# A change to a kernel

A Trainium2 kernel in raw Bass for eight cores. Each change is traced through the code before it is run; then its result is given, and at the end why.

## The inputs

From the reference program:

~~~python
D_MODEL = 1024
BATCH = 8
SEQ = 2048
DEPTH = 2
DEC_BATCH = 128
DEC_SEQ = 4
PAST_LEN = 16384
PAGE_SIZE = 128
N_MIXERS = 2
N_RET_LAYERS = (DEPTH + 1) // 2
N_SWA_LAYERS = DEPTH // 2
RET_HEADS = 4
RET_DK = 256
RET_DV = 512
RET_CHUNK = 128
SWA_Q_HEADS = 16
SWA_KV_HEADS = 4
SWA_GROUP = SWA_Q_HEADS // SWA_KV_HEADS
SWA_HEAD_DIM = 64
WINDOW = 128
SWA_BLOCK = 128
ROPE_THETA = 10000.0
D_FF = -(-8 * D_MODEL // (3 * 256)) * 256
EPS = 1e-6
kernel_name = "retnet_swa_sink_hybrid_step"
F32 = jnp.float32
def setup_inputs(seed: int = 0) -> dict:
    key = jax.random.key(seed)
    ks = jax.random.split(key, 16)
    nrm = lambda k, shape, scale: jax.random.normal(k, shape, F32) * scale
    ret_in_w = 2 * RET_HEADS * RET_DK + 2 * RET_HEADS * RET_DV
    swa_in_w = (SWA_Q_HEADS + 2 * SWA_KV_HEADS) * SWA_HEAD_DIM
    buf = min(WINDOW, PAST_LEN)
    return {
        "x_prompt": nrm(ks[0], (BATCH, SEQ, D_MODEL), 1.0),
        "x_sample": nrm(ks[1], (DEC_BATCH, DEC_SEQ, D_MODEL), 1.0),
        "state_ret": nrm(ks[2], (N_RET_LAYERS, DEC_BATCH, RET_HEADS, RET_DK, RET_DV), 0.3),
        "cache_swa_k": nrm(ks[3], (N_SWA_LAYERS, DEC_BATCH, buf, SWA_KV_HEADS, SWA_HEAD_DIM), 1.0),
        "cache_swa_v": nrm(ks[4], (N_SWA_LAYERS, DEC_BATCH, buf, SWA_KV_HEADS, SWA_HEAD_DIM), 1.0),
        "norm_mix": 1.0 + nrm(ks[5], (DEPTH, D_MODEL), 0.02),
        "norm_ffn": 1.0 + nrm(ks[6], (DEPTH, D_MODEL), 0.02),
        "w_ret_in": nrm(ks[7], (N_RET_LAYERS, D_MODEL, ret_in_w), D_MODEL ** -0.5),
        "w_ret_out": nrm(ks[8], (N_RET_LAYERS, RET_HEADS * RET_DV, D_MODEL), (RET_HEADS * RET_DV) ** -0.5),
        "w_swa_in": nrm(ks[9], (N_SWA_LAYERS, D_MODEL, swa_in_w), D_MODEL ** -0.5),
        "w_swa_out": nrm(ks[10], (N_SWA_LAYERS, SWA_Q_HEADS * SWA_HEAD_DIM, D_MODEL), (SWA_Q_HEADS * SWA_HEAD_DIM) ** -0.5),
        "swa_q_norm": 1.0 + nrm(ks[11], (N_SWA_LAYERS, SWA_HEAD_DIM), 0.02),
        "swa_k_norm": 1.0 + nrm(ks[12], (N_SWA_LAYERS, SWA_HEAD_DIM), 0.02),
        "swa_sinks": nrm(ks[13], (N_SWA_LAYERS, SWA_Q_HEADS), 1.0),
        "w_ffn_in": nrm(ks[14], (DEPTH, D_MODEL, 2 * D_FF), D_MODEL ** -0.5),
        "w_ffn_out": nrm(ks[15], (DEPTH, D_FF, D_MODEL), D_FF ** -0.5),
    }
~~~

## The kernel

This version passes the check below. Parts that the changes do not touch are left out, as marked.

~~~python
from contextlib import ExitStack
import itertools
import numpy as np
import concourse.bass as bass
import concourse.mybir as mybir
from concourse.bass_utils import run_bass_kernel_spmd
F32 = mybir.dt.float32
BF16 = mybir.dt.bfloat16
AF = mybir.ActivationFunctionType
ALU = mybir.AluOpType
AX = mybir.AxisListType
ENGS = ("pe", "act", "dve", "pool", "sp")
D = 1024
SEQ = 2048
NT = 16
NS = 64
NB = 16
TS = 4
PAST = 16384
RH, RDK, RDV = 4, 256, 512
QH, KVH, HD = 16, 4, 64
DFF = 2816
NU = DFF // 128
EPS = 1e-6
TOKS = SEQ + NS
LOOK = {"pe": 48, "act": 32, "dve": 32, "pool": 24, "sp": 24}
WINDOW = {"pe": 4000, "act": 4000, "dve": 4000, "pool": 4000, "sp": 1500}
LAT = {"pe": 0.28, "act": 0.12, "dve": 0.12, "pool": 0.15, "sp": 0.1}
SAME = {"pe": 0.0, "act": 0.06, "dve": 0.06, "pool": 0.1, "sp": 0.0}
# ... lines 30 to 35 stand in the diff
                 "know", "prio", "nbytes")
    def __init__(self, eng, emit):
        self.eng = eng
        self.emit = emit
        self.deps = []
# ... lines 41 to 43 left out
        self.slot = None
# ... lines 45 to 50 left out
        self.tbl = None
# ... lines 52 to 60 left out
        self.vid = vid
# ... lines 62 to 71 left out
        self.vb = vb
        self.fn = fn
        self.shape = fn(0).shape
# ... lines 75 to 77 left out
    def rearrange(self, pat, **kw):
        f = self.fn
        return PV(self.vb, lambda b: f(b).rearrange(pat, **kw))
    def unsqueeze(self, d):
        f = self.fn
        return PV(self.vb, lambda b: f(b).unsqueeze(d))
    def broadcast_to(self, shp):
        f = self.fn
        return PV(self.vb, lambda b: f(b).broadcast_to(shp))
# ... lines 87 to 90 left out
class Prog:
# ... lines 92 to 95 left out
        self.readers = {}
# ... lines 97 to 103 left out
        self.region = 0
        self.bias = 0
# ... lines 106 to 130 left out
    def _track(self, op, reads, writes):
        deps = op.deps
        for k in reads:
            self._first_touch(k, deps)
# ... lines 135 to 141 stand in the diff
            if w is not None:
                deps.append(w)
            rs = self.readers.get(k)
            if rs:
# ... lines 146 to 148 left out
    def op(self, eng, emit, reads=(), writes=(), after=(), dur=0.3, tbl=None):
        o = Op(eng, emit)
        o.dur = dur
        o.tbl = tbl
# ... lines 153 to 166 left out
    def dma(self, eng, out, in_, slot, reads=(), writes=(), new_gen=True, after=(), **kw):
        def emit(e, out=out, in_=in_, kw=kw):
            return e.dma_start(out=out, in_=in_, **kw)
        o = Op(eng, emit)
        o.is_dma = True
        self.nseq += 1
        o.seq = self.nseq
        o.prio = self.nseq + self.bias
        nb = 4
        for d_ in out.shape:
            nb *= d_
        o.nbytes = nb
        o.idx = len(self.ops[eng])
        self.ops[eng].append(o)
        o.deps.extend(after)
        c = self.slot_cnt.get(slot, 0)
        if new_gen:
            o.pre_slot_wait = c
        o.slot = slot
        o.cnt = c + 1
        self.slot_cnt[slot] = c + 1
        self._track(o, reads, writes)
        return o
# ... lines 190 to 216 left out
    def schedule(self):
# ... lines 218 to 223 left out
        for o in sorted(allops, key=lambda x: x.seq):
# ... lines 225 to 234 left out
            for d in ds.values():
                succ[id(d)].append((o, o.is_dma and d.is_dma and d in extra and d not in o.deps and o.pre_slot_wait == 0))
# ... lines 237 to 258 left out
        place = {v.vid: i for i, v in enumerate(vbs)}
        oldest = [0]
# ... lines 261 to 275 left out
        def decide(e):
# ... lines 277 to 282 left out
            held = 1 << 60
            for v in pins:
                if v.phys is None:
                    held = v.vid
# ... lines 287 to 289 left out
            for p, sq, i in few:
# ... lines 291 to 293 left out
                r = ready[i]
                if e == "pe" and o.reg and any(regs[g] for g in regs if g < o.reg):
                    continue
# ... lines 297 to 303 stand in the diff
                        if mk not in slot_memo:
                            slot_memo[mk] = bank_slot(*mk)
                        t, b = slot_memo[mk]
                        if t is None:
# ... lines 308 to 312 left out
                st = max(now, r)
# ... lines 314 to 323 left out
        while done < total:
# ... lines 325 to 333 left out
            if pick is None:
                left = {e: len(cand[e]) for e in ENGS}
                print("oldest", oldest[0], vbs[oldest[0]].n)
                dn = set(id(x) for e2 in ENGS for x in order[e2])
# ... lines 338 to 401 left out
    def build(self, resched=True):
# ... lines 403 to 409 left out
        while moved:
            moved = False
            for e in ENGS:
                ops = self.ops[e]
                kn = known[e]
                while ptr[e] < len(ops):
# ... lines 416 to 439 left out
                    for k, v in sorted(need.items(), key=lambda kv: -(via[kv[0]].seq if kv[0] in via else 0)):
# ... lines 441 to 443 left out
                        o.waits.append((k, v))
# ... lines 445 to 526 left out
    tt = np.tile(np.arange(TS, dtype=np.float32), NB)
# ... lines 528 to 565 left out
class Builder:
    swa_blocks = NT
    dbg = frozenset()
# ... lines 569 to 573 left out
        self.P = Prog(nc)
        self.din = {}
        self.dout = {}
# ... lines 577 to 581 left out
        self.dout[name] = self.nc.dram_tensor(name, list(shape), F32, kind="ExternalOutput").ap()
# ... lines 583 to 589 left out
    def alloc(self, name, free_shape, dtype, at=None):
        esz = 2 if dtype == BF16 else 4
        n = int(np.prod(free_shape))
        size = (n * esz + 63) // 64 * 64
        if at is None:
            off = self._find(size)
        else:
            off = at
        assert off + size <= self.R_total, ("SBUF overflow", name, off, size, self.R_total)
        for (o2, s2) in self.live.values():
            assert off + size <= o2 or o2 + s2 <= off, ("overlap live", name)
        self.live[name] = (off, size)
        self.peak = max(getattr(self, "peak", 0), off + size)
        inh = []
        for (o2, s2, n2) in self.freed:
            if not (off + size <= o2 or o2 + s2 <= off):
                inh.extend(self.P.all_ops_of(n2))
        if inh:
            self.P.inherit[name] = inh
        assert name not in self.P.keys_of, ("buffer name reused", name)
        v = self.R[:, off // 4:(off + size) // 4]
        if dtype == BF16:
            v = v.bitcast(BF16)
        v = v[:, 0:n]
        if len(free_shape) == 2:
            v = v.rearrange("p (a b) -> p a b", a=free_shape[0])
        elif len(free_shape) == 3:
            v = v.rearrange("p (a b c) -> p a b c", a=free_shape[0], b=free_shape[1])
        elif len(free_shape) == 4:
            v = v.rearrange("p (a b c d) -> p a b c d", a=free_shape[0], b=free_shape[1], c=free_shape[2])
        return v
# ... lines 621 to 628 left out
    def free(self, *names):
        for name in names:
            off, size = self.live.pop(name)
            self.freed.append((off, size, name))
    @staticmethod
    def _fsz(ap):
        n = 1
        for d_ in ap.shape[1:]:
            n *= d_
        return n
    def mm(self, out, lhsT, rhs, start, stop, reads, writes):
        return self.P.op("pe", lambda e: e.matmul(real(out), lhsT=lhsT, rhs=rhs, start=start, stop=stop), reads, writes,
                         dur=max(0.029, self._fsz(out) * 0.000422))
    def tr(self, out, in_, ident, reads, writes):
        return self.P.op("pe", lambda e: e.transpose(out=real(out), in_=in_, identity=ident), reads, writes, dur=0.06)
    _TBL = {"Silu": "silu", "Sqrt": "sqrt", "Exp": "exp", "Ln": "exp"}
    def act(self, out, in_, func, reads, writes, **kw):
        tbl = self._TBL.get(getattr(func, "name", str(func)).split(".")[-1])
# ... lines 647 to 653 stand in the diff
        if op1 is None:
            return self.P.op(eng, lambda e: e.tensor_scalar(out=out, in0=real(in0), scalar1=s1, scalar2=None, op0=op0), reads, writes,
                             dur=self._vd(out, eng))
        return self.P.op(eng, lambda e: e.tensor_scalar(out=out, in0=real(in0), scalar1=s1, scalar2=s2, op0=op0, op1=op1), reads, writes,
                         dur=self._vd(out, eng))
    def stt(self, out, in0, scalar, in1, op0, op1, reads, writes, eng="dve"):
        return self.P.op(eng, lambda e: e.scalar_tensor_tensor(out=out, in0=real(in0), scalar=scalar, in1=real(in1), op0=op0, op1=op1), reads, writes,
                         dur=self._vd(out, eng))
    def cp(self, out, in_, reads, writes, eng="dve"):
        return self.P.op(eng, lambda e: e.tensor_copy(out=out, in_=real(in_)), reads, writes, dur=self._vd(out, eng))
    def recip(self, out, in_, reads, writes):
        return self.P.op("dve", lambda e: e.reciprocal(out=out, in_=real(in_)), reads, writes, dur=self._vd(out, "dve"))
    def memset(self, ap, val, writes, eng="dve"):
        return self.P.op(eng, lambda e: e.memset(ap, val), (), writes, dur=0.1 + self._fsz(ap) / 2000.0)
    def reduce(self, out, in_, op, reads, writes):
        return self.P.op("dve", lambda e: e.tensor_reduce(out=out, in_=in_, axis=AX.X, op=op), reads, writes,
                         dur=0.12 + self._fsz(in_) / 900.0)
    def init_psum(self):
        self.PS = self.P.psum("PS", [128, 8, 512], F32)
    def bank(self, n=1, pin=False):
        vid = len(self.P.vb_of)
        vb = VBank(vid, n, pin)
        self.P.vb_of[vid] = vb
        return (vb, 0), [("ps", vid, j) for j in range(n)]
    def psf(self, i, n=1):
        vb, j = i
        PS = self.PS
        return PV(vb, lambda b: PS[:, b + j:b + j + n, :].rearrange("p a b -> p (a b)"))
    def psb(self, i):
        vb, j = i
# ... lines 684 to 689 stand in the diff
    def plan_weights(self):
        d = self.din
# ... lines 692 to 697 left out
        only = self.only
# ... lines 699 to 726 left out
        for i, (name, shp, src) in enumerate(pieces):
# ... lines 728 to 742 left out
    def resolve_evictions(self):
        for op, name in self.evictions:
            key = ("W", name)
            w = self.P.last_w.get(key)
            rs = self.P.readers.get(key, [])
# ... lines 748 to 751 left out
    def norm_setup(self):
        P = self.P
        self.gainT = self.alloc("gainT", [4, 8], F32)
        srcs = [("norm_mix", 0), ("norm_ffn", 0), ("norm_mix", 1), ("norm_ffn", 1)]
        for i, (nm, l) in enumerate(srcs):
            P.dma("sp", self.gainT[:, i, :], self.din[nm][l:l + 1, :].rearrange("o (c p) -> p (o c)", p=128), slot="gT",
                  writes=["gainT"], new_gen=False, allow_slow_non_contiguous=True)
        self.hbs = [self.alloc(f"hb{i}", [D], BF16) for i in range(2)]
# ... lines 760 to 766 stand in the diff
            self.norm_cnt += 1
            self.norm_ctx[t] = i
            hb, hk = self.hbs[i], f"hb{i}"
            st = self.nst[:, i, :]
# ... lines 771 to 784 stand in the diff
            bi, bk = self.bank()
            pb = self.psb(bi).rearrange("p (a b) -> p a b", a=8)
            for c in range(8):
                self.tr(pb[:, c, 0:n], hb[0:n, c * 128:(c + 1) * 128], self.ident[0:n, 0:n], [hk, "ident"], bk)
            self.tt(self.HT[:, :, t * 128:t * 128 + n], pb[:, :, 0:n], self.gainT[:, gi, :].unsqueeze(2).broadcast_to([128, 8, n]), ALU.mult,
                    bk + ["gainT"], [("HT", t)])
    def retention(self, next_norm):
        P = self.P
# ... lines 793 to 795 left out
        A = self.alloc
# ... lines 797 to 805 left out
        ta = A("ta", [512], F32); tb = A("tb", [512], F32)
# ... lines 807 to 809 left out
        gated = A("gated", [512], BF16); oTg = A("oTg", [4, 128], BF16)
# ... lines 811 to 821 left out
        HT, X, ident = self.HT, self.X, self.ident
# ... lines 823 to 825 left out
        def rope(ps_i, keys, n, tok0, out, outkey, scale):
            x1 = self.psf(ps_i)[:, 0:n]; x2 = self.psf((ps_i[0], ps_i[1] + 1))[:, 0:n]
            cs = rcos[:, tok0:tok0 + n]; sn = rsin[:, tok0:tok0 + n]
# ... lines 829 to 835 left out
        def proj_fm(wname, n, tok0, htkeys):
            bi, bk = self.bank(2)
# ... lines 838 to 843 left out
        def proj_tm(wname, n, tok0, htkeys):
            bi, bk = self.bank(1)
            w = self.W[wname]
            for dc in range(8):
                self.mm(self.psf(bi)[0:n, :], HT[:, dc, tok0:tok0 + n], w[:, dc, :], dc == 0, dc == 7,
                        [self.wkey[wname]] + htkeys, bk)
            return bi, bk
        def gn_elem(n, o_bank, o_keys, sgbuf, sgkey):
# ... lines 852 to 860 stand in the diff
            ti, tk = self.bank()
            pb = self.psb(ti).rearrange("p (a b) -> p a b", a=8)
            for ec in range(4):
                self.tr(pb[:, ec, 0:n], gated[0:n, ec * 128:(ec + 1) * 128], ident[0:n, 0:n], ["gated", "ident"], tk)
            self.act(oTg[:, :, 0:n], pb[:, 0:4, 0:n], AF.Copy, tk, ["oTg"])
        def gn_out(h, n, xt):
            yi, yk = self.bank(2)
# ... lines 868 to 880 left out
        for h in range(RH):
# ... lines 882 to 889 left out
            bi, bk = proj_fm(f"rq{h}", NS, SEQ, st_keys)
            rope(bi, bk, NS, SEQ, qr_s, "qr_s", 1.0)
            bi, bk = proj_fm(f"rk{h}", NS, SEQ, st_keys)
# ... lines 893 to 1002 left out
            gn_out(h, NS, NT)
        self.free("rcos", "rsin", "decT", "qrow", "kcol", "sdec", "rowmask", "qr0", "qr1", "kr0", "kr1", "qd0", "qd1", "ta", "tb",
                  "vc0", "vc1", "sg4", "sTm0", "sTm1", "ktok0", "ktok1", "gated", "oTg", "Sf", "Sb", "rst", "qr_s", "kr_s", "qd_s",
                  "v_s", "sg_s", "ktok_s", "sTm_s", "qpad0", "qpad1", "kpad0", "kpad1", "S0_0", "S0_1", "S0b")
# ... lines 1007 to 1015 stand in the diff
        uidx = 0
        for gi, G in enumerate(FFN_GROUPS):
            wg, wu, wo = self.W[f"fg{l}_{gi}"], self.W[f"fu{l}_{gi}"], self.W[f"fo{l}_{gi}"]
            kg, ku, ko = self.wkey[f"fg{l}_{gi}"], self.wkey[f"fu{l}_{gi}"], self.wkey[f"fo{l}_{gi}"]
            for si, (tok0, n, htk) in enumerate(tiles):
                ab = aT[si % 2]; abk = f"aT{t}{si % 2}"
# ... lines 1022 to 1036 left out
                for tt_ in range((n + 127) // 128):
                    m = min(128, n - tt_ * 128)
                    xt = (tok0 // 128 + tt_) if tok0 < SEQ else NT
                    yi, yk = self.bank(2)
# ... lines 1041 to 1048 left out
                    if last and gi == ng - 1:
                        if xt < NT:
                            P.dma("sp", self.dout["yp"][xt * 128:(xt + 1) * 128, :], xv, slot="yo", reads=[("X", xt)], new_gen=False)
                        else:
# ... lines 1053 to 1073 stand in the diff
                for g_ in range(2):
                    hd = 4 * hk_ + 2 * g_ + hf
                    col = hk_ * 4 + hf * 2 + g_
# ... lines 1077 to 1152 stand in the diff
            def vdst(ps, bk):
                self.act(vb[:, :, 0:64], ps[:, 256:512].rearrange("p (a b) -> p a b", a=4), AF.Copy, bk, [vbk])
                if n_ == NT - 1:
# ... lines 1156 to 1261 stand in the diff
        P.dma("sp", vs_out[:, 0:124, :], cv[:, 4:128, :], slot="vso")
        self.free("vf", "vaug0", "vaug1", "vaug2", "qT0", "qT1", "kTd0", "kTd1", "kTd2", "pT0", "pT1", "o_n", "oT", "dn")
        vfs = A("vfs", [256], F32); vdn = A("vdn", [4, 2, 64], BF16)
        qT_s = A("qT_s", [8, NS], BF16); kTd_s = A("kTd_s", [4, NS], BF16)
        pn = A("pn", [16, NS], BF16)
# ... lines 1267 to 1291 stand in the diff
            for hk_ in range(4):
                self.mm(self.psf((si[0], si[1] + hf))[0:NS, hk_ * 128:(hk_ + 1) * 128], kTd_s[hf * 64:(hf + 1) * 64, hk_, :],
                        qT_s[hf * 64:(hf + 1) * 64, 2 * hk_:2 * hk_ + 2, :], True, True, ["kTd_s", "qT_s"], [sk_[hf]])
        for hk_ in range(4):
# ... lines 1296 to 1307 left out
        for hk_ in range(4):
# ... lines 1309 to 1315 left out
        for b in range(NB):
# ... lines 1317 to 1336 left out
            for hf in range(2):
                self.act(pc4[:, :, hf, :], self.psf((si[0], si[1] + hf))[:, 0:32].rearrange("p (k x) -> p k x", k=4), AF.Exp, [sk_[hf]], [pck],
                         scale=HD ** -0.5)
# ... lines 1340 to 1347 left out
        for hk_ in range(4):
# ... lines 1349 to 1353 left out
        for hk_ in range(4):
# ... lines 1355 to 1359 left out
        for hf2 in range(2):
            yi, yk = self.bank(2)
            for hf in range(2):
                idx = 0
                for hk_ in range(4):
                    for g_ in range(2):
                        cch = 2 * hk_ + g_
                        lh = o_sn[hf * 64:(hf + 1) * 64, hk_ * 4 + hf * 2 + g_, :]
                        self.mm(self.psf((yi[0], yi[1] + hf))[0:NS, :], lh, wso[hf * 64:(hf + 1) * 64, cch, hf2 * 512:(hf2 + 1) * 512],
                                idx == 0, idx == 7, ["o_sn", kso], [yk[hf]])
                        idx += 1
            xh = xv[:, hf2 * 512:(hf2 + 1) * 512]
# ... lines 1372 to 1379 stand in the diff
        P = self.P
        inp, outp = self.inp, self.outp
        inp("xp", [SEQ, D]); inp("xs", [NS, D]); inp("state", [NB, RH, RDK, RDV]); inp("ck", [NB, 128, 256]); inp("cv", [NB, 128, 256])
        inp("norm_mix", [2, D]); inp("norm_ffn", [2, D])
# ... lines 1384 to 1390 left out
        st = self.stage
        if isinstance(st, (set, frozenset, tuple, list)):
            self.only = set(st)
        else:
            self.only = set(["ret", "ffn0", "swa", "ffn1"][:min(int(st), 4)])
        self.init_mem(R_F32)
        self.init_psum()
        self.X = self.alloc("Xbuf", [NT + 1, D], F32)
# ... lines 1399 to 1406 stand in the diff
        self.nmask = self.alloc("nmask", [NS], BF16)
        self.rcos = self.alloc("rcos", [TOKS], BF16)
        self.rsin = self.alloc("rsin", [TOKS], BF16)
# ... lines 1410 to 1417 left out
        for t in range(NT):
            xl.append(P.dma("sp", self.X[:, t, :], self.din["xp"][t * 128:(t + 1) * 128, :], slot=("x", t), writes=[("X", t)],
                            after=([xl[t - 4]] if t >= 4 else [])))
# ... lines 1421 to 1427 stand in the diff
        else:
            self.free("rcos", "rsin")
            for t in allt:
                self.norm_tile(1, t)
# ... lines 1432 to 1436 left out
        if "ffn0" in only:
            self.ffn(0, last=False, next_norm=nn(2))
        else:
# ... lines 1440 to 1447 stand in the diff
        if "ffn1" in only:
            self.ffn(1, last=True)
# ... lines 1450 to 1483 left out
    rs = res.results
# ... lines 1485 to 1493 left out
~~~

## The check

Each version is built for the chip and then run in the instruction-level simulator with its race detector on. The run must end, and the outputs must be finite and agree with the reference within bounds. A version can fail by a data race, a semaphore race, a deadlock, NaN or inf, wrong values, a read of memory that it has not written, or a refusal by the build. The simulator fills memory that was never written with NaN and refuses most reads of bytes that still belong to an earlier tile.

## Change 1, to the kernel above

~~~diff
--- before.py
+++ after.py
@@ -30,6 +30,7 @@
 TBL_PEN = 120
 EPS_T = 0.05
 RESERVE = 2
+AHEAD = 12
 DMA_RATE = 190e3
 class Op:
     __slots__ = ("eng", "emit", "deps", "idx", "sig", "sigcnt", "slot", "cnt", "is_dma", "waits", "pre_slot_wait", "seq", "dur", "tbl", "reg", "vbs", "fin",
@@ -135,7 +136,10 @@
             w = self.last_w.get(k)
             if w is not None:
                 deps.append(w)
-            self.readers.setdefault(k, []).append(op)
+            rs = self.readers.setdefault(k, [])
+            if isinstance(k, tuple) and k[0] == "ps":
+                deps.extend(q for q in rs if q.eng != op.eng)
+            rs.append(op)
         for k in writes:
             self._first_touch(k, deps)
             w = self.last_w.get(k)
@@ -297,7 +301,7 @@
                 bad = False
                 for vb in o.vbs:
                     if vb.phys is None:
-                        if vb.vid > held:
+                        if vb.vid > held or place.get(vb.vid, 0) > oldest[0] + AHEAD:
                             bad = True
                             break
                         mk = (vb.n, place.get(vb.vid, -1) == oldest[0])
@@ -647,7 +651,7 @@
         return self.P.op("act", lambda e: e.activation(out=real(out), in_=real(in_), func=func, **kw), reads, writes,
                          dur=(0.38 if "accum_out" in kw else 0.19) + self._fsz(out) * 0.000833, tbl=tbl)
     def _vd(self, out, eng):
-        return 0.2 + self._fsz(out) * 0.0022 if eng == "pool" else 0.15 + self._fsz(out) * 0.00104
+        return 0.25 + self._fsz(out) * 0.0022 if eng == "pool" else 0.15 + self._fsz(out) * 0.00104
     def tt(self, out, in0, in1, op, reads, writes, eng="dve"):
         return self.P.op(eng, lambda e: e.tensor_tensor(out=out, in0=real(in0), in1=real(in1), op=op), reads, writes, dur=self._vd(out, eng))
     def ts(self, out, in0, s1, s2, op0, op1, reads, writes, eng="dve"):
@@ -684,6 +688,7 @@
         PS = self.PS
         return PV(vb, lambda b: PS[:, b + j, :].bitcast(BF16))
 W_ELEMS = 24576
+MASK_POOL = (1, 3)
 FFN_GROUPS = [4, 4, 4, 4, 3, 3]
 R_F32 = 53150
 class Mega(Builder):
@@ -760,7 +765,10 @@
         self.nst = self.alloc("nst", [2, 4], F32)
         self.norm_cnt = 0
         self.norm_ctx = {}
-    def norm_tile(self, gi, t, part="ab", lnexp=False):
+    def rsq(self, out, in_, n, keys):
+        self.ts(in_, in_, EPS, None, ALU.add, None, keys, keys, eng="pool")
+        self.tt(out, in_, self.mhalf[0:n, :].broadcast_to(list(in_.shape)), ALU.pow, keys + ["mhalf"], keys, eng="pool")
+    def norm_tile(self, gi, t, part="ab"):
         n = 128 if t < NT else NS
         if "a" in part:
             i = self.norm_cnt % 2
@@ -771,14 +779,9 @@
             sk = ("nst", i)
             xk = ("X", t)
             x = self.X[0:n, t, :]
-            self.act(hb[0:n, :], x, AF.Square, [xk], [hk, sk], accum_out=st[0:n, 0:1])
-            if lnexp:
-                self.act(st[0:n, 1:2], st[0:n, 0:1], AF.Ln, [sk, "epsb"], [sk], scale=1.0 / D, bias=self.epsb[0:n, 0:1])
-                self.act(st[0:n, 2:3], st[0:n, 1:2], AF.Exp, [sk], [sk], scale=-0.5)
-            else:
-                self.act(st[0:n, 1:2], st[0:n, 0:1], AF.Sqrt, [sk, "epsb"], [sk], scale=1.0 / D, bias=self.epsb[0:n, 0:1])
-                self.recip(st[0:n, 2:3], st[0:n, 1:2], [sk], [sk])
-            self.ts(hb[0:n, :], x, st[0:n, 2:3], None, ALU.mult, None, [xk, sk], [hk])
+            self.act(hb[0:n, :], x, AF.Square, [xk], [hk, sk], scale=D ** -0.5, accum_out=st[0:n, 0:1])
+            self.rsq(st[0:n, 1:2], st[0:n, 0:1], n, [sk])
+            self.act(hb[0:n, :], x, AF.Copy, [xk, sk], [hk], scale=st[0:n, 1:2])
         if "b" in part:
             i = self.norm_ctx.pop(t)
             hb, hk = self.hbs[i], f"hb{i}"
@@ -852,9 +855,8 @@
             i = gcnt[0] % 2
             gcnt[0] += 1
             r_ = rst[:, i, :]; rk = ("rst", i)
-            self.act(gated[0:n, :], self.psf(o_bank)[0:n, :], AF.Square, o_keys, ["gated", rk], accum_out=r_[0:n, 0:1])
-            self.act(r_[0:n, 1:2], r_[0:n, 0:1], AF.Sqrt, [rk, "epsb"], [rk], scale=1.0 / RDV, bias=self.epsb[0:n, 0:1])
-            self.recip(r_[0:n, 2:3], r_[0:n, 1:2], [rk], [rk])
+            self.act(gated[0:n, :], self.psf(o_bank)[0:n, :], AF.Square, o_keys, ["gated", rk], scale=RDV ** -0.5, accum_out=r_[0:n, 0:1])
+            self.rsq(r_[0:n, 2:3], r_[0:n, 0:1], n, [rk])
             self.stt(gated[0:n, :], self.psf(o_bank)[0:n, :], r_[0:n, 2:3], sgbuf[0:n, :], ALU.mult, ALU.mult,
                      o_keys + [rk, sgkey], ["gated"])
         def gn_tr(n):
@@ -1007,9 +1009,11 @@
     def ffn(self, l, last, next_norm=None):
         P = self.P
         A = self.alloc
-        t = f"f{l}"
-        sgl = [A(f"sgl{t}{i}", [512], BF16) for i in range(2)]
-        aT = [A(f"aT{t}{i}", [4, 512], BF16) for i in range(2)]
+        t = ""
+        if l == 0:
+            self.sgl = [A(f"sgl{i}", [512], BF16) for i in range(2)]
+            self.aT = [A(f"aT{i}", [4, 512], BF16) for i in range(2)]
+        sgl, aT = self.sgl, self.aT
         HT, X = self.HT, self.X
         tiles = [(s * 512, 512, [("HT", 4 * s + i) for i in range(4)]) for s in range(4)] + [(SEQ, NS, [("HT", NT)])]
         ng = len(FFN_GROUPS)
@@ -1053,21 +1057,18 @@
                             P.dma("sp", self.dout["ys"][:, :], xv, slot="yo", reads=[("X", xt)], new_gen=False)
                 for xt in pend_norm:
                     next_norm(xt)
-        self.free(*[f"sgl{t}{i}" for i in range(2)], *[f"aT{t}{i}" for i in range(2)])
     def swa_consts(self):
         P = self.P
         A = self.alloc
         c = self.din
         scos = A("scos", [NT + 1, 32], F32); ssin = A("ssin", [NT + 1, 32], F32)
-        gqk = A("gqk", [20, 64], F32)
+        gq = A("gq", [2, 64], F32)
         esink = A("esink", [16], F32); esinkp = A("esinkp", [16], F32)
         ones = A("ones", [128], BF16)
         P.dma("sp", scos, c["c_scos"][:, :, :], slot="c0", writes=["scos"])
         P.dma("sp", ssin, c["c_ssin"][:, :, :], slot="c1", writes=["ssin"])
-        for hh in range(16):
-            P.dma("sp", gqk[:, hh, :], c["swa_q_norm"][0:1, :].partition_broadcast(128), slot="c5", writes=[("gqk", hh)], new_gen=False)
-        for hh in range(4):
-            P.dma("sp", gqk[:, 16 + hh, :], c["swa_k_norm"][0:1, :].partition_broadcast(128), slot="c5", writes=[("gqk", 16 + hh)], new_gen=False)
+        P.dma("sp", gq[:, 0, :], c["swa_q_norm"][0:1, :].partition_broadcast(128), slot="c5", writes=[("gq", 0)])
+        P.dma("sp", gq[:, 1, :], c["swa_k_norm"][0:1, :].partition_broadcast(128), slot="c8", writes=[("gq", 1)])
         P.dma("sp", esink, c["swa_sinks"][0:1, :].partition_broadcast(128), slot="c6", writes=["esink"])
         for hk_ in range(4):
             for hf in range(2):
@@ -1077,76 +1078,75 @@
                     P.dma("sp", esinkp[:, col:col + 1], c["swa_sinks"][0:1, hd:hd + 1].partition_broadcast(128), slot="c7",
                           writes=[("esinkp", col)], new_gen=False)
         self.memset(ones, 1.0, ["ones"])
-        self.swa_c = (scos, ssin, gqk, esink, esinkp, ones)
+        self.swa_c = (scos, ssin, gq, esink, esinkp, ones)
     def swa(self, next_norm):
         P = self.P
         A = self.alloc
         c = self.din
         HT, X, ident = self.HT, self.X, self.ident
-        scos, ssin, gqk, esink, esinkp, ones = self.swa_c
+        scos, ssin, gq, esink, esinkp, ones = self.swa_c
         band, cmask, nmask = self.band, self.cmask, self.nmask
-        gqk_keys = [("gqk", i) for i in range(20)]
         esp_keys = [("esinkp", i) for i in range(16)]
         self.act(esink, esink, AF.Exp, ["esink"], ["esink"])
         self.act(esinkp, esinkp, AF.Exp, esp_keys, ["esinkp"])
-        qk = A("qk", [20, 64], F32); sq = A("sq", [20, 64], BF16); qkr = A("qkr", [20, 64], F32)
-        ta = A("sta", [20, 32], F32); tb = A("stb", [20, 32], F32)
-        sst = A("sst", [3, 20], F32)
-        q_r = A("q_r", [16, 64], BF16); kdup = A("kdup", [4, 2, 64], BF16)
+        qa = A("qa", [20, 64], F32); qb_ = A("qb_", [20, 64], F32); sq = A("sq", [20, 64], BF16)
+        tabs = [A(f"tabs{i}", [4, 64], F32) for i in range(2)]
+        sst = A("sst", [2, 2, 20], F32)
+        q_rs = [A(f"q_r{i}", [16, 64], BF16) for i in range(1)]; kdups = [A(f"kdup{i}", [4, 2, 64], BF16) for i in range(2)]
+        kf = A("kf", [256], F32)
         vf = A("vf", [256], F32)
         vaug = [A(f"vaug{i}", [4, 65], BF16) for i in range(3)]
         qTs = [A(f"qT{i}", [8, 128], BF16) for i in range(2)]
         kTd = [A(f"kTd{i}", [4, 128], BF16) for i in range(3)]
-        pT = [A(f"pT{i}", [2, 512], BF16) for i in range(2)]
+        pT = [A(f"pT{i}", [2, 4, 128], BF16) for i in range(2)]
         o_n = A("o_n", [16, 64], BF16); oT = A("oT", [8, 128], BF16)
-        dn = A("dn", [2, 4], F32)
+        dn = A("dn", [2, 2, 8], F32)
         for i in range(3):
             self.memset(vaug[i][:, :, 64:65], 1.0, [f"vaug{i}"])
         wsi = [self.W[f"si{j}"] for j in range(3)]
         ksi = [self.wkey[f"si{j}"] for j in range(3)]
         wso, kso = self.W["so"], self.wkey["so"]
-        def front_proj(n, tok0, htk):
+        fcnt = [0]
+        def front(n, tok0, htk, tbl, vdst_ops, kf32):
+            i2 = fcnt[0] % 2
+            fcnt[0] += 1
+            tb_ = tabs[i2]; tbk = f"tabs{i2}"
+            q_r, qrk = q_rs[0], "q_r0"
+            kd, kdk = kdups[i2], f"kdup{i2}"
+            for w in range(2):
+                for j, src in enumerate((scos, ssin)):
+                    self.tt(tb_[0:n, 2 * w + j, :].rearrange("p (a b) -> p a b", a=2), gq[0:n, w, :].rearrange("p (a b) -> p a b", a=2),
+                            src[0:n, tbl, :].unsqueeze(1).broadcast_to([n, 2, 32]), ALU.mult,
+                            [("gq", w), "scos" if j == 0 else "ssin"], [(tbk, 2 * w + j)], eng="pool")
+            b1, bk1 = self.bank(1)
+            for dc in range(8):
+                self.mm(self.psf(b1)[0:n, :], HT[:, dc, tok0:tok0 + n], wsi[2][:, dc, :], dc == 0, dc == 7, [ksi[2]] + htk, bk1)
             b2, bk2 = self.bank(2)
-            b1, bk1 = self.bank(1)
-            bi = [b2, (b2[0], 1), b1]
-            bk = bk2 + bk1
-            for j in range(3):
+            for j in range(2):
                 for dc in range(8):
-                    self.mm(self.psf(bi[j])[0:n, :], HT[:, dc, tok0:tok0 + n], wsi[j][:, dc, :], dc == 0, dc == 7, [ksi[j]] + htk, [bk[j]])
-            return bi, bk
-        def front_parts(n, tbl, bi, bk, vdst_ops):
-            psq = self.psf(bi[0], 2)
-            ps = self.psf(bi[2], 1)
-            qkf = qk.rearrange("p a b -> p (a b)")
-            sqf = sq.rearrange("p a b -> p (a b)")
-            x1 = qk[0:n, :, 0:32]; x2 = qk[0:n, :, 32:64]
-            cs = scos[0:n, tbl, :].unsqueeze(1).broadcast_to([n, 20, 32]); sn = ssin[0:n, tbl, :].unsqueeze(1).broadcast_to([n, 20, 32])
-            def p0():
-                self.act(qkf[0:n, 0:1024], psq[0:n, :], AF.Copy, bk[0:2], ["qk"])
-                self.act(qkf[0:n, 1024:1280], ps[0:n, 0:256], AF.Copy, bk[2:3], ["qk"])
-                vdst_ops(ps, bk[2:3])
-                self.act(sqf[0:n, :], qkf[0:n, :], AF.Square, ["qk"], ["sq"])
-            def p1():
-                self.reduce(sst[0:n, 0, :], sq[0:n], ALU.add, ["sq"], [("sst", 0)])
-                self.act(sst[0:n, 1, :], sst[0:n, 0, :], AF.Ln, [("sst", 0), "epsb"], [("sst", 1)], scale=1.0 / HD, bias=self.epsb[0:n, 0:1])
-                self.act(sst[0:n, 2, :], sst[0:n, 1, :], AF.Exp, [("sst", 1)], [("sst", 2)], scale=-0.5)
-                self.tt(qk[0:n], qk[0:n], sst[0:n, 2, :].unsqueeze(2).broadcast_to([n, 20, 64]), ALU.mult, ["qk", ("sst", 2)], ["qk"])
-                self.tt(qk[0:n], qk[0:n], gqk[0:n], ALU.mult, ["qk"] + gqk_keys, ["qk"])
-            def p2():
-                self.tt(ta[0:n], x1, cs, ALU.mult, ["qk", "scos"], ["sta"])
-                self.tt(tb[0:n], x2, sn, ALU.mult, ["qk", "ssin"], ["stb"])
-                self.tt(qkr[0:n, :, 0:32], ta[0:n], tb[0:n], ALU.subtract, ["sta", "stb"], ["qkr"])
-            def p3():
-                self.tt(ta[0:n], x2, cs, ALU.mult, ["qk", "scos"], ["sta"])
-                self.tt(tb[0:n], x1, sn, ALU.mult, ["qk", "ssin"], ["stb"])
-                self.tt(qkr[0:n, :, 32:64], ta[0:n], tb[0:n], ALU.add, ["sta", "stb"], ["qkr"])
-                self.act(q_r[0:n], qkr[0:n, 0:16, :], AF.Copy, ["qkr"], ["q_r"])
-                self.act(kdup[0:n], qkr[0:n, 16:20, :].unsqueeze(2).broadcast_to([n, 4, 2, 64]), AF.Copy, ["qkr"], ["kdup"])
-            return [p0, p1, p2, p3]
-        def qkv_front(n, tok0, htk, tbl, vdst_ops):
-            bi, bk = front_proj(n, tok0, htk)
-            for p in front_parts(n, tbl, bi, bk, vdst_ops):
-                p()
+                    self.mm(self.psf((b2[0], j))[0:n, :], HT[:, dc, tok0:tok0 + n], wsi[j][:, dc, :], dc == 0, dc == 7, [ksi[j]] + htk, [bk2[j]])
+            pk = self.psf(b1)[0:n, 0:256].rearrange("p (a b) -> p a b", a=4)
+            pq = self.psf(b2, 2)[0:n, :].rearrange("p (a b) -> p a b", a=16)
+            ss, sk = sst[0:n, i2, 0, :], ("sst", i2)
+            rs = sst[0:n, i2, 1, :]
+            self.act(sq[0:n, 16:20, :], pk, AF.Square, bk1, [("sq", 1)], scale=HD ** -0.5)
+            self.act(sq[0:n, 0:16, :], pq, AF.Square, bk2, [("sq", 0)], scale=HD ** -0.5)
+            vdst_ops(self.psf(b1), bk1)
+            for buf, bkey, j in ((qa, "qa", 0), (qb_, "qb_", 1)):
+                self.tt(buf[0:n, 16:20, :], pk, tb_[0:n, 2 + j, :].unsqueeze(1).broadcast_to([n, 4, 64]), ALU.mult, bk1 + [(tbk, 2 + j)], [(bkey, 1)])
+                self.tt(buf[0:n, 0:16, :], pq, tb_[0:n, j, :].unsqueeze(1).broadcast_to([n, 16, 64]), ALU.mult, bk2 + [(tbk, j)], [(bkey, 0)])
+            self.reduce(ss, sq[0:n], ALU.add, [("sq", 0), ("sq", 1)], [sk])
+            self.rsq(rs, ss, n, [sk])
+            al = [("qa", 0), ("qa", 1)]; bl = [("qb_", 0), ("qb_", 1)]
+            self.tt(qa[0:n, :, 0:32], qa[0:n, :, 0:32], qb_[0:n, :, 32:64], ALU.subtract, al + bl, al, eng="pool")
+            self.tt(qa[0:n, :, 32:64], qa[0:n, :, 32:64], qb_[0:n, :, 0:32], ALU.add, al + bl, al, eng="pool")
+            self.tt(kd[0:n], qa[0:n, 16:20, :].unsqueeze(2).broadcast_to([n, 4, 2, 64]),
+                    rs[:, 16:20].unsqueeze(2).unsqueeze(3).broadcast_to([n, 4, 2, 64]), ALU.mult, [("qa", 1), sk], [kdk])
+            self.tt(q_r[0:n], qa[0:n, 0:16, :], rs[:, 0:16].unsqueeze(2).broadcast_to([n, 16, 64]), ALU.mult, [("qa", 0), sk], [qrk])
+            if kf32:
+                self.tt(kf[0:n].rearrange("p (a b) -> p a b", a=4), qa[0:n, 16:20, :], rs[:, 16:20].unsqueeze(2).broadcast_to([n, 4, 64]),
+                        ALU.mult, [("qa", 1), sk], ["kf"])
+            return q_r, qrk, kd, kdk
         nblk = self.swa_blocks
         def mk_vdst(n_):
             vb = vaug[n_ % 3]; vbk = f"vaug{n_ % 3}"
@@ -1156,106 +1156,97 @@
                     self.act(vf, ps[:, 256:512], AF.Copy, bk, ["vf"])
                     P.dma("sp", self.dout["vp"][:, :], vf, slot="vpo", reads=["vf"])
             return vdst
-        def front_tr(n_):
+        def front_tr(n_, fr):
+            q_r, qrk, kd, kdk = fr
             qT = qTs[n_ % 2]; qTk = f"qT{n_ % 2}"
             ktb = kTd[n_ % 3]; ktk = f"kTd{n_ % 3}"
             if n_ == NT - 1:
-                P.dma("sp", self.dout["kp"][:, :], qkr[:, 16:20, :].rearrange("p a b -> p (a b)"), slot="kpo", reads=["qkr"])
+                P.dma("sp", self.dout["kp"][:, :], kf, slot="kpo", reads=["kf"])
+            ti, tk = self.bank()
+            pb = self.psb(ti).rearrange("p (a b) -> p a b", a=8)
+            for hk_ in range(4):
+                self.tr(pb[:, hk_, :], kd[:, hk_, :, :].rearrange("p a b -> p (a b)"), ident, [kdk, "ident"], tk)
+            self.act(ktb, pb[:, 0:4, :], AF.Copy, tk, [ktk])
             ti, tk = self.bank()
             pb = self.psb(ti).rearrange("p (a b) -> p a b", a=8)
             for cc in range(8):
-                self.tr(pb[:, cc, :], q_r[:, 2 * cc:2 * cc + 2, :].rearrange("p a b -> p (a b)"), ident, ["q_r", "ident"], tk)
+                self.tr(pb[:, cc, :], q_r[:, 2 * cc:2 * cc + 2, :].rearrange("p a b -> p (a b)"), ident, [qrk, "ident"], tk)
             self.act(qT, pb, AF.Copy, tk, [qTk])
-            ti, tk = self.bank()
-            pb = self.psb(ti).rearrange("p (a b) -> p a b", a=8)
-            for hk_ in range(4):
-                self.tr(pb[:, hk_, :], kdup[:, hk_, :, :].rearrange("p a b -> p (a b)"), ident, ["kdup", "ident"], tk)
-            self.act(ktb, pb[:, 0:4, :], AF.Copy, tk, [ktk])
         def scores(n_, hk_):
             qT = qTs[n_ % 2]; qTk = f"qT{n_ % 2}"
             kbs = ([n_ - 1] if n_ > 0 else []) + [n_]
             nkb = len(kbs)
+            m0 = 0 if n_ > 0 else 1
             pt = pT[hk_ % 2]; ptk = f"pT{hk_ % 2}"
             si, sk_ = self.bank(2)
             w_ = nkb * 256
             for kbi, kb_ in enumerate(kbs):
                 for hf in range(2):
-                    self.mm(self.psf((si[0], si[1] + hf))[:, kbi * 256:(kbi + 1) * 256],
+                    self.mm(self.psf((si[0], hf))[:, kbi * 256:(kbi + 1) * 256],
                             kTd[kb_ % 3][hf * 64:(hf + 1) * 64, hk_, :], qT[hf * 64:(hf + 1) * 64, 2 * hk_:2 * hk_ + 2, :],
                             True, True, [f"kTd{kb_ % 3}", qTk], [sk_[hf]])
-            m0 = 0 if n_ > 0 else 1
-            for hf in range(2):
-                self.act(pt[:, hf, 0:w_], self.psf((si[0], si[1] + hf))[:, 0:w_], AF.Exp, [sk_[hf]], [ptk], scale=HD ** -0.5)
-                pv4 = pt[:, hf, 0:w_].rearrange("p (k g q) -> p k g q", g=2, q=128)
-                self.tt(pv4, pv4, band[:, m0:m0 + nkb, :].unsqueeze(2).broadcast_to([128, nkb, 2, 128]), ALU.mult, [ptk, "band"], [ptk])
-        def pvnorm(n_, hk_):
+            src = self.psf(si, 2).rearrange("p (h x) -> p h x", h=2)[:, :, 0:w_].rearrange("p h (k x) -> p h k x", k=nkb)
+            dst = pt[:, m0:2, :, :].rearrange("p k (h g) q -> p h k (g q)", h=2)
+            self.act(dst, src, AF.Exp, sk_, [ptk], scale=HD ** -0.5)
+            pv3 = pt[:, m0:2, :, :]
+            self.tt(pv3, pv3, band[:, m0:2, :].unsqueeze(2).broadcast_to([128, nkb, 4, 128]), ALU.mult, [ptk, "band"], [ptk],
+                    eng="pool" if hk_ in MASK_POOL else "dve")
+        pvb = [None]
+        def pvmm(n_, hk_):
             kbs = ([n_ - 1] if n_ > 0 else []) + [n_]
             nkb = len(kbs)
+            m0 = 0 if n_ > 0 else 1
             pt = pT[hk_ % 2]; ptk = f"pT{hk_ % 2}"
-            pvi, pvk = self.bank()
-            pv = self.psf(pvi)[:, 0:260].rearrange("p (a b) -> p a b", a=4)
+            if hk_ % 2 == 0:
+                pvb[0] = self.bank(2)
+            pvi, pvk = pvb[0]
+            pv = self.psf((pvi[0], hk_ % 2))[:, 0:260].rearrange("p (a b) -> p a b", a=4)
             for j in range(4):
                 hf, g_ = j % 2, j // 2
                 for kbi, kb_ in enumerate(kbs):
-                    self.mm(pv[:, j, :], pt[:, hf, kbi * 256 + g_ * 128:kbi * 256 + g_ * 128 + 128], vaug[kb_ % 3][:, hk_, :],
-                            kbi == 0, kbi == nkb - 1, [ptk, f"vaug{kb_ % 3}"], pvk)
-            self.tt(dn[:, 0, :], pv[:, :, 64], esink[:, 4 * hk_:4 * hk_ + 4], ALU.add, pvk + ["esink"], [("dn", 0)])
-            self.recip(dn[:, 1, :], dn[:, 0, :], [("dn", 0)], [("dn", 1)])
-            self.tt(o_n[:, 4 * hk_:4 * hk_ + 4, :], pv[:, :, 0:64], dn[:, 1, :].unsqueeze(2).broadcast_to([128, 4, 64]), ALU.mult,
-                    pvk + [("dn", 1)], ["o_n"])
+                    self.mm(pv[:, j, :], pt[:, m0 + kbi, hf * 2 + g_, :], vaug[kb_ % 3][:, hk_, :],
+                            kbi == 0, kbi == nkb - 1, [ptk, f"vaug{kb_ % 3}"], [pvk[hk_ % 2]])
+            if hk_ % 2 == 1:
+                pr = hk_ // 2
+                pv2 = self.psf(pvi, 2).rearrange("p (b x) -> p b x", b=2)[:, :, 0:260].rearrange("p b (a c) -> p b a c", a=4)
+                d0 = dn[:, 0, pr * 4:pr * 4 + 8] if False else dn[:, pr, 0, :]
+                d1 = dn[:, pr, 1, :]
+                self.tt(d0.rearrange("p (b a) -> p b a", b=2), pv2[:, :, :, 64], esink[:, 8 * pr:8 * pr + 8].rearrange("p (b a) -> p b a", b=2),
+                        ALU.add, pvk + ["esink"], [("dn", pr)])
+                self.recip(d1, d0, [("dn", pr)], [("dn", pr)])
+                self.tt(o_n[:, 8 * pr:8 * pr + 8, :].rearrange("p (b a) d -> p b a d", b=2), pv2[:, :, :, 0:64],
+                        d1.rearrange("p (b a) -> p b a", b=2).unsqueeze(3).broadcast_to([128, 2, 4, 64]), ALU.mult,
+                        pvk + [("dn", pr)], [("o_n", pr)])
         def o_tr(n_):
             ti, tk = self.bank()
             pb = self.psb(ti).rearrange("p (a b) -> p a b", a=8)
             for cc in range(8):
-                self.tr(pb[:, cc, :], o_n[:, 2 * cc:2 * cc + 2, :].rearrange("p a b -> p (a b)"), ident, ["o_n", "ident"], tk)
+                self.tr(pb[:, cc, :], o_n[:, 2 * cc:2 * cc + 2, :].rearrange("p a b -> p (a b)"), ident, [("o_n", cc // 4), "ident"], tk)
             self.act(oT, pb, AF.Copy, tk, ["oT"])
         def o_mm(n_):
             yi, yk = self.bank(2)
             for hf in range(2):
                 for cc in range(8):
-                    self.mm(self.psf((yi[0], yi[1] + hf)), oT[:, cc, :], wso[:, cc, hf * 512:(hf + 1) * 512], cc == 0, cc == 7, ["oT", kso], [yk[hf]])
+                    self.mm(self.psf((yi[0], hf)), oT[:, cc, :], wso[:, cc, hf * 512:(hf + 1) * 512], cc == 0, cc == 7, ["oT", kso], [yk[hf]])
             xv = X[:, n_, :]
             self.tt(xv, xv, self.psf(yi, 2), ALU.add, [("X", n_)] + yk, [("X", n_)])
             next_norm(n_, "a")
-        if nblk > 0:
-            bi, bk = front_proj(128, 0, [("HT", 0)])
-            for p in front_parts(128, 0, bi, bk, mk_vdst(0)):
-                p()
-            front_tr(0)
-        for n_ in range(nblk + 1):
-            cur = n_ < nblk
-            nxt = n_ + 1 < nblk
-            prv = n_ - 1 if n_ > 0 else None
-            parts = None
-            if cur:
-                scores(n_, 0)
-            if prv is not None:
-                o_tr(prv)
-            for hk_ in range(4):
-                if cur:
-                    if hk_ + 1 < 4:
-                        scores(n_, hk_ + 1)
-                    pvnorm(n_, hk_)
-                if hk_ == 0 and nxt:
-                    bi, bk = front_proj(128, (n_ + 1) * 128, [("HT", n_ + 1)])
-                    parts = front_parts(128, n_ + 1, bi, bk, mk_vdst(n_ + 1))
-                    parts[0]()
-                if hk_ == 1 and prv is not None:
-                    o_mm(prv)
-                if hk_ == 1 and nxt:
-                    parts[1]()
-                if hk_ == 2 and nxt:
-                    parts[2]()
-                if hk_ == 2 and prv is not None:
-                    next_norm(prv, "b")
-                if hk_ == 3 and nxt:
-                    parts[3]()
-            if nxt:
-                front_tr(n_ + 1)
-        if "nosample" in self.dbg:
-            self.free("scos", "ssin", "gqk", "esink", "esinkp", "ones", "qk", "sq", "qkr", "sta", "stb", "sst", "q_r", "kdup",
-                      "vf", "vaug0", "vaug1", "vaug2", "qT0", "qT1", "kTd0", "kTd1", "kTd2", "pT0", "pT1", "o_n", "oT", "dn")
-            return
+        for n_ in range(nblk):
+            if n_ == 0:
+                front_tr(0, front(128, 0, [("HT", 0)], 0, mk_vdst(0), False))
+            fr = None
+            for pr in range(2):
+                scores(n_, 2 * pr)
+                scores(n_, 2 * pr + 1)
+                if pr == 0 and n_ + 1 < nblk:
+                    fr = front(128, (n_ + 1) * 128, [("HT", n_ + 1)], n_ + 1, mk_vdst(n_ + 1), n_ + 1 == NT - 1)
+                pvmm(n_, 2 * pr)
+                pvmm(n_, 2 * pr + 1)
+            if fr is not None:
+                front_tr(n_ + 1, fr)
+            o_tr(n_)
+            o_mm(n_)
+            next_norm(n_, "b")
         ck, cv = c["ck"], c["cv"]
         ks_out, vs_out = self.dout["ks"], self.dout["vs"]
         P.dma("sp", ks_out[:, 0:124, :], ck[:, 4:128, :], slot="kso")
@@ -1267,25 +1258,25 @@
         kc = [A(f"kc{i}", [256], F32) for i in range(2)]; vcc = [A(f"vcc{i}", [256], F32) for i in range(2)]
         kcd = A("kcd", [4, 2, 64], BF16); vcd = [A(f"vcd{i}", [4, 2, 64], BF16) for i in range(2)]
         kTc = A("kTc", [4, 128], BF16); pc = [A(f"pc{i}", [16, TS], BF16) for i in range(2)]
-        dsb = A("dsb", [16, NS], F32); o_sn = A("o_sn", [16, NS], BF16)
         def vdst_s(ps, bk):
             self.act(vfs[0:NS, :], ps[0:NS, 256:512], AF.Copy, bk, ["vfs"])
             self.act(vdn[0:NS], ps[0:NS, 256:512].rearrange("p (a b) -> p a b", a=4).unsqueeze(2).broadcast_to([NS, 4, 2, 64]), AF.Copy,
                      bk, ["vdn"])
-        qkv_front(NS, SEQ, [("HT", NT)], NT, vdst_s)
+        q_r, qrk, kdup, kdk = front(NS, SEQ, [("HT", NT)], NT, vdst_s, True)
+        self.free("qa", "qb_", "sq", "tabs0", "tabs1", "sst")
+        dsb = A("dsb", [16, NS], F32); o_sn = A("o_sn", [16, NS], BF16)
         for b in range(NB):
-            P.dma("sp", ks_out[b, 124:128, :], qkr[4 * b:4 * b + 4, 16:20, :].rearrange("p a b -> p (a b)"), slot="kso2", reads=["qkr"],
-                  new_gen=False)
+            P.dma("sp", ks_out[b, 124:128, :], kf[4 * b:4 * b + 4, :], slot="kso2", reads=["kf"], new_gen=False)
             P.dma("sp", vs_out[b, 124:128, :], vfs[4 * b:4 * b + 4, :], slot="vso2", reads=["vfs"], new_gen=False)
         ti, tk = self.bank()
         pb = self.psb(ti).rearrange("p (a b) -> p a b", a=8)
         for cc in range(8):
-            self.tr(pb[:, cc, 0:NS], q_r[0:NS, 2 * cc:2 * cc + 2, :].rearrange("p a b -> p (a b)"), ident[0:NS, 0:NS], ["q_r", "ident"], tk)
+            self.tr(pb[:, cc, 0:NS], q_r[0:NS, 2 * cc:2 * cc + 2, :].rearrange("p a b -> p (a b)"), ident[0:NS, 0:NS], [qrk, "ident"], tk)
         self.act(qT_s, pb[:, :, 0:NS], AF.Copy, tk, ["qT_s"])
         ti, tk = self.bank()
         pb = self.psb(ti).rearrange("p (a b) -> p a b", a=8)
         for hk_ in range(4):
-            self.tr(pb[:, hk_, 0:NS], kdup[0:NS, hk_, :, :].rearrange("p a b -> p (a b)"), ident[0:NS, 0:NS], ["kdup", "ident"], tk)
+            self.tr(pb[:, hk_, 0:NS], kdup[0:NS, hk_, :, :].rearrange("p a b -> p (a b)"), ident[0:NS, 0:NS], [kdk, "ident"], tk)
         self.act(kTd_s, pb[:, 0:4, 0:NS], AF.Copy, tk, ["kTd_s"])
         si, sk_ = self.bank(2)
         for hf in range(2):
@@ -1372,8 +1363,8 @@
             for hf in range(2):
                 self.tt(xh, xh, self.psf((yi[0], yi[1] + hf))[0:NS, :], ALU.add, [("X", NT), yk[hf]], [("X", NT)])
         next_norm(NT)
-        self.free("scos", "ssin", "gqk", "esink", "esinkp", "ones", "qk", "sq", "qkr", "sta", "stb", "sst",
-                  "q_r", "kdup",
+        self.free("scos", "ssin", "gq", "esink", "esinkp", "ones",
+                  "q_r0", "kdup0", "kdup1", "kf",
                   "vfs", "vdn", "qT_s", "kTd_s", "pn", "kc0", "kc1", "vcc0", "vcc1", "kcd", "vcd0", "vcd1", "kTc", "pc0", "pc1",
                   "dsb", "o_sn")
     def build(self, consts):
@@ -1399,8 +1390,8 @@
         self.HT = self.alloc("HTbuf", [8, TOKS], BF16)
         self.WA = self.alloc("WAbuf", [W_ELEMS], BF16)
         self.ident = self.alloc("ident", [128], BF16)
-        self.epsb = self.alloc("epsb", [1], F32)
-        self.memset(self.epsb, EPS, ["epsb"])
+        self.mhalf = self.alloc("mhalf", [1], F32)
+        self.memset(self.mhalf, -0.5, ["mhalf"])
         P.dma("pool", self.ident, self.din["c_ident"][:, :], slot="cid", writes=["ident"])
         self.band = self.alloc("band", [2, 128], BF16)
         self.cmask = self.alloc("cmask", [TS], BF16)
@@ -1421,7 +1412,7 @@
         self.plan_weights()
         only = self.only
         self.norm_setup()
-        nn = lambda gi, le=False: (lambda t, part="ab": self.norm_tile(gi, t, part, lnexp=le))
+        nn = lambda gi, le=False: (lambda t, part="ab": self.norm_tile(gi, t, part))
         allt = list(range(NT)) + [NT]
         if "ret" in only:
             self.retention(nn(1))
@@ -1440,8 +1431,7 @@
             for t in allt:
                 self.norm_tile(2, t)
         if "swa" in only:
-            self.swa(nn(3, True))
-            self.P.region = 1
+            self.swa(nn(3))
         else:
             for t in allt:
                 self.norm_tile(3, t)
~~~

### Trace

1. The hunks in order.
   - `AHEAD = 12` is new.
   - `_track` makes a reader of a `("ps", …)` key depend on earlier readers on other engines.
   - `schedule` defers a virtual bank more than 12 places past the oldest.
   - The Pool cost is 0.25, and `MASK_POOL` is new.
   - `rsq` runs on Pool with `mhalf`; `norm_tile` and `gn_elem` use it.
   - `ffn` keeps `sgl0/1` and `aT0/1` across both calls.
   - `gq` replaces `gqk`.
   - `swa` gets `qa`, `qb_`, `tabs`, `sst`, `kf`, a new `front`, a reshaped `pT`, paired PV banks and a plain loop.
   - The sample path frees early and allocates `dsb` and `o_sn` later.
   - `epsb` becomes `mhalf`, and `P.region = 1` goes.

2. Can the new reader edge form a cycle? `deps.extend(q for q in rs if q.eng != op.eng)` runs before `rs.append(op)`, so every edge points to an earlier op. In `front`, ACT reads `bk1` for Square and for `vdst`, then DVE reads it for `qa` and `qb_`. Those reads are now serial. The Trainium skill's PSUM page says two engines reading one bank and quadrant collide, so the edge adds order where it is needed. It removes none.

3. Can `AHEAD` starve the scheduler? With `place` equal to `oldest[0]` the new test reads p > p + 12, which is false. The oldest bank is never refused by this clause. `bank_slot` is left out, so its handling of two-bank groups cannot be traced. The new clause only makes young groups wait.

4. Does the new loop need more than 8 banks at once? For n_=0, pr=0 the groups are scores 2, scores 2, front 1+2, PV 2, in program order. PV depends on `pT`, which comes from the earlier scores. Front's banks drain through `sq`, `qa` and `qb_`, whose previous readers belong to earlier ops. `scores(n_,2)` writes `pT0` after `pvmm(n_,0)` read it, and that is also earlier. Each of these buffer waits points backward in program order. Nine banks of demand serialise and no circle is visible.

5. Is `rsq` right and legal? Square with `scale=D ** -0.5` accumulates sum(x²/D), the mean. Pool adds EPS, then raises to `mhalf`. `self.memset(self.mhalf, -0.5, ["mhalf"])` fills [128,1] under that key, and `rsq` reads `mhalf[0:n, :]` broadcast to [n,1] or [n,20]. All operands are fp32 in SBUF, which GpSimd may access. In `gn_elem` the result goes to column 2 and `stt` reads column 2. The final ACT Copy in `norm_tile` takes `scale=st[0:n, 1:2]`, the column just written; the skill's ScalarE page allows a [128,1] scale pointer. Whether the build takes `ALU.pow` in a Pool tensor_tensor the Trainium skill does not say. That stays a residual risk.

6. Does rsq's chain keep its order? The `ts` reads and writes `keys`, and the `tt` reads `keys`. `_track` records write-to-read and read-to-write, so Pool's in-place add is a dependency of the pow and the pow one of the consumer. The two `nst`, `rst` and `sst` halves have separate keys.

7. Is the rope algebra kept? `tabs` row 2w+j is gain times cos (j=0) or sin (j=1), with each 32-wide table repeated over both halves. So qa = [x1·g1·cos, x2·g2·cos] and qb_ = [x1·g1·sin, x2·g2·sin]. Pool forms qa[0:32] − qb_[32:64] = x1g1cos − x2g2sin, and qa[32:64] + qb_[0:32] = x2g2cos + x1g1sin. The second op does not read what the first wrote. The per-head `rs` factor commutes with rotation. Queries use rows 0,1 and keys rows 2,3, as written.

8. Do `pT` indices match? Scores put columns kbi*256 + g*128 + q in bank hf. The exp views the source as p h k (g q) and the destination `pt[:, m0:2]` as p k (h g) q → p h k (g q), shape [128,2,nkb,256]. For n_=0, m0=1, w_=256: only k=1 is written, and PV reads `pt[:, 1 + 0, …]`. For n_=8, m0=0: kbi 0 and 1 read k=0 and 1. The slice hf*2+g_ agrees. The mask uses `band[:, m0:2]`. No unwritten slot is read. Pool masks hk_ 1 and 3 in SBUF only.

9. Do the paired PV groups disturb each other? hk_=0 writes bank 0 of the pair and hk_=1 bank 1, 260 columns each. Within a bank the four j groups run one after another, each finished before the next start. DVE reads both keys after hk_=1. The skill's zero region is one bank, so the second bank's start leaves the first alone. `esink[:, 8*pr:8*pr+8]` and `o_n` heads 4hk+j match b,a order. `o_tr` reads `("o_n", cc // 4)`: chunks 0 to 3 hold heads 0 to 7, pair 0.

10. Does SBUF still fit? The limit is taken as 53150·4 = 212600.
    - Xbuf 69632, HT 33792 and WA 49152 make 152576.
    - ident, mhalf, band, cmask and nmask add 1024; gainT, hb and nst add 4288: 157888.
    - scos, ssin, gq, esink, esinkp and ones add 5248: 163136.
    - sgl and aT add 10240: 173376.
    - swa adds qa 5120, qb_ 5120, sq 2560, tabs 2048, sst 320, q_r 2048, kdup 2048, kf 1024, vf 1024, vaug 1728, qT 4096, kTd 3072, pT 4096, o_n 2048, oT 2048 and dn 128, which is 38528.

    The total is 211904, leaving 696 bytes.

11. Can fragmentation spend 696 bytes? rcos and rsin leave a hole of 8448. With first fit and constants allocated before ffn: 8448−5248−2048 (sgl) −1024 (tabs0) = 128, and `dn` takes exactly 128. With constants after ffn: 8448−2048−4096−2176 = 128, taken by esink and esinkp. Both orders waste nothing. `_find` and further allocations are left out, so the margin is thin without being visibly broken.

12. Are the sample buffers safe? After the first free, 18240 bytes go and 14080 come in. `qa` and `qb_` free 10240 for dsb 4096 and o_sn 2048. `alloc` inherits all ops of overlapped names, and that free follows `front`, which holds the last readers of qa. `kf` is written with `kf32=True` for block 15 and for the sample; its DMA reads are tracked before the overwrite. `kd` and `q_r` come back by key.

13. Does `t = ""` break keys? `abk = f"aT{t}{si % 2}"` gives aT0/aT1, the allocated names. The second ffn reuses them under the same keys, so hazards against the first are tracked. The `gq` rows have one writer each, slots c5 and c8.

14. Forecast: no printed line gives a wrong value or an unordered access. The riskiest new access is the ACT and DVE reading of one front bank, closed by the `deps.extend` line. The remaining doubts are the 696-byte margin and the Pool pow, either of which would be a refusal by the build. A pass is expected.

Verdict before the run: it passes the check (chance of passing: 73 in 100).

### Result

The version passed the check.

## Why change 1 passed

A near version failed with a data race:

~~~text
PsumBankConflict: PSUM bank conflict (core 0): DVE READ(PS) and the earlier Activation READ(PS) both use PSUM bank 0, partitions 0-31, and nothing orders them: the earlier instruction is Activation instruction #678 and engine DVE is only synchronized with Activation instructions through #676.
Prior Instruction I-13875 : ACT Activation out=[dt.bfloat16@R_set+93408:[[106300, 128], [1, 256]]] in=[dt.float32@PS_set:[[4096, 128], [1, 256]], 0, 0.125, 0] func=ActivationFunctionType.Square 
[cut]
~~~

From that version to this one:

~~~diff
--- before.py
+++ after.py
@@ -137,5 +137,8 @@
             if w is not None:
                 deps.append(w)
-            self.readers.setdefault(k, []).append(op)
+            rs = self.readers.setdefault(k, [])
+            if isinstance(k, tuple) and k[0] == "ps":
+                deps.extend(q for q in rs if q.eng != op.eng)
+            rs.append(op)
         for k in writes:
             self._first_touch(k, deps)
~~~

The weakest place is the new `front`. In one PSUM bank, ACT reads `pk` for Square and `vdst_ops` reads the V columns. DVE then reads `pk` again for `qa` and `qb_`. Neither engine writes the bank, so write tracking gives the DVE reads only PE's matmuls to depend on.

`deps.extend(q for q in rs if q.eng != op.eng)` adds the missing edge. It runs for `("ps", …)` keys before `rs.append(op)`, so it always points to an earlier op.

The near version lacks exactly this line and its `("ps", …)` test. Its message shows an ACT Square over 256 fp32 columns with scale 0.125, which is `HD ** -0.5`: the K-part Square. The DVE instruction is not printed; it is likely the `qa` or `qb_` product on `pk`. DVE was synchronized only through Activation #676, while the read was #678.

The rule comes from the message and from the Trainium skill's PSUM page: two engines on one bank and quadrant collide, two reads included, even at disjoint columns.

Before the change, `swa` read its projection banks through ACT alone. `gn_elem` did read one bank from both engines, but its DVE `stt` waited for the statistics derived from ACT's Square. The simulator pass says nothing about timing on a chip; that was not run.

The trace in hindsight. The forecast was right, by the right cause. Step 2 decided it, finding the mixed ACT and DVE reads and the line that orders them. The SBUF sum recounts to 211904 of 212600 bytes, 696 left. The near version's printed output offset, 93408 bf16 elements, puts `sq` at byte 184768, which fits step 11's case with constants allocated before `ffn`, if the allocations are the same. The pass settles the doubts on space and on whether the build takes `ALU.pow` on Pool. Steps 3, 4 and 11 rested on left-out lines (`bank_slot`, `_find`); no deadlock or overflow occurred.

To carry over. When a change makes a second engine read a PSUM bank that one engine read alone before, check that something orders the two reads, since tracking only writes against reads leaves them free to collide.
